# Two-layer network: latent attention with gated convolution, then a recurrent scan

A Trainium2 kernel in Tile, and a series of changes to it. Each change is traced through the code, then its result is given.

Layer 0 projects the normalised tokens into query and key/value latents, attends over eight heads, and runs four 128-channel blocks of a gated 31-tap convolution; layer 1 is a recurrent mixer with its own projections and scan. Most matrix products split each operand into a rounded part and a remainder and add three matmuls per block (`mm3`). The convolution blocks are Python generators (`conv`, `conv2`) that the code steps between other work; their results go to the DRAM tile `cvd`, which `conv_norm` later loads, normalises and stores back. Tiles live in pools in SBUF, PSUM and DRAM; in SBUF and PSUM, tiles of one tag share a fixed number of slots. The framework derives the waits from which instruction reads or writes which tile, and a slot passes on once every access to its earlier tile is finished.

## The kernel

This version passes the check below. Parts that the changes do not touch are left out, as marked.

~~~python
import math
from contextlib import ExitStack
import numpy as np
import concourse.bass as bass
import concourse.tile as tile
from concourse import mybir
F32 = mybir.dt.float32
F32R = mybir.dt.float32r
AF = mybir.ActivationFunctionType
ALU = mybir.AluOpType
AX = mybir.AxisListType
PSUM = bass.MemoryType.PSUM
DRAM = bass.MemoryType.DRAM
P = 128
D = 1024
KB = D // P
NCTX = 256
NLAT = 1024
T = NCTX + NLAT
TT = [(0, 256), (256, 512), (768, 512)]
NTK = T // P
EPS = 1e-6
HID = 2816
NHB = HID // P
QK = 96
NH = 8
CONVW = 31
HP = 400
ISQ = QK ** -0.5
class Ctx:
    pass
def f32(ap):
    return ap.bitcast(F32)
class Kern:
    def __init__(self, tc, I, C, out, dbg=None):
        self.tc, self.nc, self.I, self.C, self.out, self.dbg = tc, tc.nc, I, C, out, dbg or {}
    def dump(self, name, ap):
        if name in self.dbg:
            self.nc.sync.dma_start(self.dbg[name], ap)
    def split(self, hi, lo, src):
        self.nc.scalar.activation(hi, src, AF.Copy)
        return self.nc.vector.tensor_tensor(lo, src, f32(hi), op=ALU.subtract)
    def mm3(self, ps, wh, wl, xh, xl, start, stop):
        mm = self.nc.tensor.matmul
        mm(ps, wh, xh, start=start, stop=False)
        mm(ps, wh, xl, start=False, stop=False)
        mm(ps, wl, xh, start=False, stop=stop)
    def load_w(self, src, k=KB, m=P):
        raw = self.W.tile([P, KB, P], F32, tag="raw", name="raw", bufs=self.wraw)
        hi = self.W.tile([P, KB, P], F32R, tag="whi", name="whi", bufs=self.wbuf)
        lo = self.W.tile([P, KB, P], F32R, tag="wlo", name="wlo", bufs=self.wbuf)
        r, h, l = raw[:, :k, :m], hi[:, :k, :m], lo[:, :k, :m]
        self.nc.sync.dma_start(r, src.rearrange("(k p) m -> p k m", p=P))
        self.split(h, l, r)
        return h, l
    def load_w_rows(self, src):
        n = src.shape[1]
        raw = self.W.tile([P, KB, P], F32, tag="raw", name="raw", bufs=self.wraw)
        hi = self.W.tile([P, KB, P], F32R, tag="whi", name="whi", bufs=self.wbuf)
        lo = self.W.tile([P, KB, P], F32R, tag="wlo", name="wlo", bufs=self.wbuf)
# ... lines 61 to 64 left out
    def setup(self, st):
        nc, tc, I = self.nc, self.tc, self.I
        G = self.G = st.enter_context(tc.tile_pool(name="G", bufs=1, reuse_waits="tile"))
        DR = self.DR = st.enter_context(tc.tile_pool(name="DR", bufs=1, space=DRAM))
        self.ident = G.tile([P, P], F32, name="ident")
        nc.scalar.dma_start(self.ident, self.C["ident"])
        self.ones = G.tile([P, P], F32, name="ones")
        nc.vector.memset(self.ones, 1.0)
        self.eps = G.tile([P, 1], F32, name="eps")
        nc.vector.memset(self.eps, EPS)
        self.silc = G.tile([P, KB, 32], F32, name="silc")
        nc.vector.memset(self.silc, 0.0)
        self.mod = [G.tile([P, 48, 2], F32, tag=f"mod{l}", name=f"mod{l}") for l in range(2)]
        self.gs = G.tile([P, 2, 2, 2, KB], F32, name="gs")
        self.par = {}
    def params(self, *groups):
        nc, tc, I = self.nc, self.tc, self.I
        rows = {
            "A": ["c", "c_ctx", "ada_b", "norm_mix"],
            "B": ["mla_q_norm", "mla_kv_norm", "conv_b", "conv_ln_g", "conv_ln_b", "rw_k_k", "rw_k_a",
                  "rw_w0", "rw_a0", "rw_r_k", "rw_ln_g", "rw_ln_b", "norm_ffn"],
            "C": ["conv_w"],
            "M": ["rw_mu"],
        }
        for g in groups:
            rt = self.G.tile([P, P], F32, tag="rt", name="rt", bufs=1)
            nc.vector.memset(rt, 0.0)
            r = 0
            where = {}
            for nm in rows[g]:
                a = I[nm]
                n = int(np.prod(a.shape)) // P
                sh = list(a.shape)
                if len(sh) == 1:
                    a2 = a.rearrange("(b p) -> b p", p=P)
                elif len(sh) == 2:
                    a2 = a.rearrange("a (b p) -> (a b) p", p=P)
                elif len(sh) == 3:
                    a2 = a.rearrange("a c (b p) -> (a c b) p", p=P)
                elif nm == "rw_r_k":
                    a2 = a.rearrange("a c (h e) d -> (a c h) (e d)", e=2)
                else:
                    a2 = a.rearrange("a c e (b p) -> (a c e b) p", p=P)
                (nc.sync if g == "A" else nc.gpsimd).dma_start(rt[r:r + n, :], a2)
                where[nm] = (r, n)
                r += n
            ps = self.psM.tile([P, 512], F32, tag="m", name="ps")[:, :P]
            nc.tensor.transpose(ps, rt, self.ident)
            ct = self.G.tile([P, P], F32, tag="par" + g, name="par" + g)
            nc.vector.tensor_copy(ct, ps)
            for nm, (r, n) in where.items():
                self.par[nm] = ct[:, r:r + n]
            if g == "A":
                nc.scalar.activation(self.silc[:, :, 0], self.par["c"], AF.Silu)
                nc.scalar.activation(self.silc[:, :, 1], self.par["c_ctx"], AF.Silu)
    def ada(self, l, g0, g1, pool, bufs, psA, psT):
        nc = self.nc
        for g in range(g0, g1):
            pa = psA.tile([P, 512], F32, tag="o", name="ada")[:, :256]
            for kb in range(KB):
                raw = pool.tile([P, D], F32, tag="araw", name="araw", bufs=bufs)
                nc.sync.dma_start(raw, self.I["ada_w"][l][kb * P:(kb + 1) * P, g * D:(g + 1) * D])
                for j in range(4):
                    nc.tensor.matmul(pa[32 * j:32 * j + 32], self.silc[:, kb], raw[:, 256 * j:256 * j + 256], start=kb == 0, stop=kb == KB - 1)
                if kb == KB - 1:
                    rows = pool.tile([P, 256], F32, tag="adr", name="adr", bufs=1)
                    nc.vector.tensor_copy(rows, pa)
                    pt = psT.tile([P, 512], F32, tag="o" if psA is psT else "m", name="adt")
                    for q in range(2):
                        nc.tensor.transpose(pt[:, q * P:(q + 1) * P], rows[:, q * P:(q + 1) * P], self.ident)
                    o = self.mod[l][:, g * 8:g * 8 + 8].rearrange("p (j q) s -> p j q s", q=2)
                    b = self.par["ada_b"][:, l * 48 + g * 8:l * 48 + g * 8 + 8].rearrange("p (j q) -> p j q", q=2)
                    nc.vector.tensor_tensor(o, pt[:, 0:256].rearrange("p (q j x) -> p j q x", q=2, j=4)[:, :, :, 0:2],
                                            b[:, :, :, None].to_broadcast([P, 4, 2, 2]), op=ALU.add)
                yield
# ... lines 140 to 145 left out
    def rstd_bcast(self, src, n, scale, eps, pool, psum, tag="nn", bufs=3):
        nc = self.nc
        nb = n // P
        ps = [psum.tile([P, 512], F32, tag=tag, name="cps", bufs=bufs) for _ in range(nb)]
        for i, x in enumerate(src):
            for b in range(nb):
                nc.tensor.matmul(ps[b][:, 0:2], x[0][:, b * P:(b + 1) * P], self.ones[:, 0:2], start=i == 0, stop=x[1])
        r = pool.tile([P, 4], F32, tag="rstd", name="rstd", bufs=2)
        for b in range(nb):
            nc.scalar.activation(r[:, b:b + 1], ps[b][:, 0:1], AF.Sqrt, bias=eps, scale=scale)
        nc.vector.reciprocal(r[:, :nb], r[:, :nb])
        pb = psum.tile([P, 512], F32, tag=tag, name="cpb", bufs=bufs)
        for b in range(nb):
            nc.tensor.matmul(pb[:, b * P:(b + 1) * P], r[:, b:b + 1].to_broadcast([P, P]), self.ident, start=True, stop=True)
        return pb
    def norm_mod(self, h, l, which, pool, psum):
        nc = self.nc
        s = int(h.shape[2] == NCTX)
        for c0 in range(0, h.shape[2], 256):
            c = slice(c0, c0 + 256)
            def squares():
                for fb in range(0, KB, 2):
                    sq = pool.tile([P, 2, 256], F32, tag="sq", name="sq", bufs=2)
# ... lines 169 to 172 left out
            for fb in range(KB):
                t = pool.tile([P, 256], F32, tag="nt", name="nt", bufs=3)
# ... lines 175 to 177 left out
    def norm_split(self, h, l, which, hi, lo, pool, psum):
        nc = self.nc
        for c, fb, t, sh in self.norm_mod(h, l, which, pool, psum):
            nc.scalar.activation(hi[:, fb, c], t, AF.Identity, bias=sh)
            nc.vector.scalar_tensor_tensor(lo[:, fb, c], t, sh, f32(hi[:, fb, c]), op0=ALU.add, op1=ALU.subtract)
    def load_hT(self, t0, n, dst, pool, psum, xb=4):
        nc = self.nc
        xin = []
        for b in range(n // P):
            x = pool.tile([P, D], F32, tag="xin", name="xin", bufs=xb)
# ... lines 188 to 191 left out
        for fb in range(KB):
            ps = psum.tile([P, 512], F32, tag="nn", name="tps")
# ... lines 194 to 199 left out
    def layer0_mix(self):
        nc, tc, I = self.nc, self.tc, self.I
        self.cvd = self.DR.tile([4, P, T], F32, name="cvd")
        self.o0d = self.DR.tile([4, P, T], F32, name="o0d")
        w_in = I["even_w_in"][0]
        HR = (slice(0, 64), slice(64, 128))
        L = 15 + NCTX + 15 + 15 + NLAT + 15
        with ExitStack() as st:
            pool = lambda s, **k: s.enter_context(tc.tile_pool(reuse_waits="tile", **k))
            psM = pool(st, name="psM", bufs=3, space=PSUM)
            psS = pool(st, name="psS", bufs=2, space=PSUM)
            psO = pool(st, name="psO", bufs=2, space=PSUM)
            self.psM = psM
            left = ExitStack()
            A = pool(left, name="A0", bufs=1)
            ah = A.tile([P, KB, T], F32R, name="ah")
            al = A.tile([P, KB, T], F32R, name="al")
            W = pool(left, name="W0", bufs=1)
            self.W, self.wraw, self.wbuf = W, 2, 2
            with tc.tile_pool(name="T0", bufs=1, side="right", reuse_waits="tile") as tp:
                self.params("A", "B")
                xs = []
                ss = tp.tile([P, NTK], F32, name="ss")
                for b in range(NTK):
                    x = tp.tile([P, D], F32, tag="xin", name="xin", bufs=NTK)
                    r = b * P
                    nc.scalar.dma_start(x, I["ctx"][0][r:r + P] if r < NCTX else I["x"][0][r - NCTX:r - NCTX + P])
                    sq = tp.tile([P, D], F32, tag="sq", name="sq", bufs=1)
# ... lines 228 to 236 left out
                for t0, n in TT:
                    s = int(t0 == 0)
                    for fb in range(KB):
                        ps = psM.tile([P, 512], F32, tag="m", name="tps")
                        for i in range(n // P):
                            nc.tensor.transpose(ps[:, i * P:(i + 1) * P], xs[t0 // P + i][:, fb * P:(fb + 1) * P], self.ident)
                        t = tp.tile([P, 512], F32, tag="nt", name="nt", bufs=3)
# ... lines 244 to 248 left out
            Z = pool(right, name="Z", bufs=1, side="right")
            zh = Z.tile([P, 4, T], F32R, name="zh")
            zl = Z.tile([P, 4, T], F32R, name="zl")
            zr = Z.tile([P, NTK, 32], F32, name="zr")
            rq = Z.tile([P, 2, NTK], F32, name="rq")
            yps = [None] * 4
            def mm_in(ps, w, t0, n):
                for kb in range(KB):
                    self.mm3(ps[:, :n], w[0][:, kb], w[1][:, kb], ah[:, kb, t0:t0 + n], al[:, kb, t0:t0 + n], kb == 0, kb == KB - 1)
            def glu(j):
                yp = yps[j] = Z.tile([P, L], F32, tag="yp", name="yp", bufs=3)
                for a, b in ((0, 15), (15 + NCTX, 45 + NCTX), (45 + NCTX + NLAT, L)):
                    nc.gpsimd.memset(yp[:, a:b], 0.0)
                ws = [self.load_w(w_in[:, c0 + P * j:c0 + P * (j + 1)]) for c0 in (544, 1056)]
                for t0, n in TT:
                    pp = []
                    for w, pq, tg in ((ws[0], psS, "s"), (ws[1], psO, "o")):
                        pp.append(pq.tile([P, 512], F32, tag=tg, name="pg"))
                        mm_in(pp[-1], w, t0, n)
                    o = yp[:, 15 + t0:15 + t0 + n] if t0 == 0 else yp[:, 45 + t0:45 + t0 + n]
                    nc.scalar.activation(o, pp[1][:, :n], AF.Sigmoid)
                    nc.vector.tensor_tensor(o, o, pp[0][:, :n], op=ALU.mult)
            cw = lambda j, w: self.par["conv_w"][:, w * 4 + j:w * 4 + j + 1]
            def conv_out(j, co):
                nc.sync.dma_start(self.cvd[j][:, 0:NCTX], co[:, 0:NCTX])
                nc.sync.dma_start(self.cvd[j][:, NCTX:T], co[:, 30 + NCTX:30 + T])
            def conv(j):
                yp = yps[j]
                co = Z.tile([P, L - 30], F32, tag="co", name="co", bufs=1)
                nc.vector.tensor_scalar(co, yp[:, 0:L - 30], cw(j, 0), self.par["conv_b"][:, j:j + 1], op0=ALU.mult, op1=ALU.add)
                for w in range(1, CONVW):
                    nc.vector.scalar_tensor_tensor(co, yp[:, w:w + L - 30], cw(j, w), co, op0=ALU.mult, op1=ALU.add)
                    yield
                conv_out(j, co)
            def conv2(j):
                yp = yps[j]
                co = E.tile([P, L - 30], F32, tag="co2", name="co2", bufs=1)
                hn = (L - 30) // 2
                for c in (0, hn):
                    nc.scalar.activation(co[:, c:c + hn], yp[:, c:c + hn], AF.Identity, scale=cw(j, 0), bias=self.par["conv_b"][:, j:j + 1])
                for w in range(1, CONVW):
                    for c in (0, hn):
                        pr = E.tile([P, hn], F32, tag="cpr", name="cpr", bufs=2)
                        nc.scalar.activation(pr, yp[:, w + c:w + c + hn], AF.Copy, scale=cw(j, w))
                        nc.gpsimd.tensor_tensor(co[:, c:c + hn], co[:, c:c + hn], pr, op=ALU.add)
                    yield
                conv_out(j, co)
            def steps(gen, k=1000):
                for _ in range(k):
                    next(gen, None)
            with tc.tile_pool(name="T1", bufs=1, side="right", reuse_waits="tile") as tp:
                ada = self.ada(0, 2, 6, tp, 3, psO, psM)
                for j in range(4):
                    wz = self.load_w(w_in[:, P * j:P * (j + 1)])
                    g = self.par["mla_q_norm" if j < 2 else "mla_kv_norm"][:, j % 2:j % 2 + 1]
                    zq2 = tp.tile([P, T], F32, tag="zq2", name="zq2", bufs=2)
                    if j % 2 == 0:
                        zprev = zq2
                    for t0, n in TT:
                        ps = psS.tile([P, 512], F32, tag="s", name="pz")
# ... lines 309 to 316 left out
                    if j % 2 == 1:
                        ps = psM.tile([P, 512], F32, tag="m", name="pr")
# ... lines 319 to 324 left out
                zs = tp.tile([32, T], F32, name="zs")
                for t0, n in TT:
                    ps = psM.tile([P, 512], F32, tag="m", name="pzr")
# ... lines 328 to 331 left out
                pt = psM.tile([P, 512], F32, tag="m", name="pzt")
# ... lines 333 to 337 left out
                self.params("C", "M")
            glu(0)
            B = pool(right, name="PT", bufs=1, side="right")
            gq = B.tile([P, 2, 32], F32, name="gq")
            gc = B.tile([P, 2], F32, name="gc")
# ... lines 343 to 346 left out
            rc = [B.tile([P, NTK, 32], F32, name=f"rc{i}") for i in range(2)]
            rs = [B.tile([P, NTK, 32], F32, name=f"rs{i}") for i in range(2)]
# ... lines 349 to 359 left out
            vts = [B.tile([P, NTK, 192], F32, name="vt0"), None]
            nc.gpsimd.memset(vts[0][:, :, 64:128], 1.0)
            def pair(p, wp, wn):
                vt = vts[p % 2]
                raw, wh, wl = (wp.tile([P, 896], dt, tag=tg, name=tg, bufs=wn).rearrange("p (k m) -> p k m", k=2)
# ... lines 365 to 368 left out
                qk = [B.tile([P, NTK, 2, QK], F32, tag=f"tm{i}", name=f"tm{i}") for i in range(2)]
                for tk in range(NTK):
                    ps = psM.tile([P, 512], F32, tag="m", name="pqkv")
# ... lines 372 to 385 left out
                ss = B.tile([P, 2, NTK * 2], F32, tag="ss", name="ss", bufs=2)
                for i in range(2):
                    t = qk[i].rearrange("p a h d -> p (a h) d")
                    for hf in range(4):
                        sq = B.tile([P, 5, QK], F32, tag="sq", name="sq", bufs=2)
# ... lines 391 to 394 left out
                for i in range(2):
# ... lines 396 to 398 left out
                    r2 = B.tile([P, NTK, 2, 32], F32, tag="r2", name="r2")
# ... lines 400 to 409 left out
            steps(conv(0))
            for j in (1, 2, 3):
                glu(j)
            left.close()
            E = pool(left, name="AE", bufs=1)
            N = pool(left, name="AT", bufs=1)
            vts[1] = N.tile([P, NTK, 192], F32, name="vt1")
            nc.gpsimd.memset(vts[1][:, :, 64:128], 1.0)
            ths = [[N.tile([P, T], F32R, name=f"th{i}{k}") for k in range(2)] for i in range(2)]
            tls = [[N.tile([P, T], F32R, name=f"tl{i}{k}") for k in range(2)] for i in range(2)]
# ... lines 420 to 422 left out
            def head(i, qk):
                h = i % 2
                th, tl = [x[h] for x in ths], [x[h] for x in tls]
                def by_feature(e, t0, n):
                    ps = psM.tile([P, 512], F32, tag="m", name="ptr")
                    for b in range(n // P):
                        nc.tensor.transpose(ps[0:QK, b * P:(b + 1) * P], qk[e][:, t0 // P + b, h], self.ident)
                    g, hi = gc[0:QK, e:e + 1], th[e][0:QK, t0:t0 + n]
                    nc.scalar.activation(hi, ps[0:QK, :n], AF.Copy, scale=g)
                    nc.vector.scalar_tensor_tensor(tl[e][0:QK, t0:t0 + n], ps[0:QK, :n], g, f32(hi), op0=ALU.mult, op1=ALU.subtract)
                for e in (1, 0):
                    for t0, n in TT[1:] + TT[:1]:
                        by_feature(e, t0, n)
            def maxima(i):
                th, tl = [x[i % 2] for x in ths], [x[i % 2] for x in tls]
                mx = N.tile([P, NTK, 3], F32, tag="mx", name="mx", bufs=2)
                mr = N.tile([P, NTK], F32, tag="mr", name="mr", bufs=2)
                for t0, n in TT[1:] + TT[:1]:
                    tks = range(t0 // P, (t0 + n) // P)
                    for tk in tks:
                        for c, (k0, kn) in enumerate(TT if t0 else TT[:1]):
                            ps = psM.tile([P, 512], F32, tag="m", name="ps_m")
                            nc.tensor.matmul(ps[:, :kn], th[0][0:QK, tk * P:(tk + 1) * P], th[1][0:QK, k0:k0 + kn], start=True, stop=True)
                            nc.vector.tensor_reduce(mx[:, tk, c:c + 1] if t0 else mr[:, tk:tk + 1], ps[:, :kn], axis=AX.X, op=ALU.max)
                    if t0:
                        nc.vector.tensor_reduce(mr[:, tks.start:tks.stop], mx[:, tks.start:tks.stop], axis=AX.X, op=ALU.max)
                    ps = psM.tile([P, 512], F32, tag="m", name="pmr")
                    for b, tk in enumerate(tks):
                        nc.tensor.matmul(ps[QK:QK + 1, b * P:(b + 1) * P], mr[:, tk:tk + 1], self.ident, start=True, stop=True)
                    last = self.split(th[0][QK:QK + 1, t0:t0 + n], tl[0][QK:QK + 1, t0:t0 + n], ps[QK:QK + 1, :n])
                return last
            def scores(i, k, t0, n):
                th, tl = [x[i % 2] for x in ths], [x[i % 2] for x in tls]
                ps = psS.tile([P, 512], F32, tag="s", name="ps_s")
                ks = slice(k * P, (k + 1) * P)
                self.mm3(ps[:, :n], th[1][0:QK + 1, ks], tl[1][0:QK + 1, ks], th[0][0:QK + 1, t0:t0 + n], tl[0][0:QK + 1, t0:t0 + n], True, True)
                pt = N.tile([P, 512], F32, tag="pt", name="pt", bufs=7)
                nc.scalar.activation(pt[:, :n], ps[:, :n], AF.Exp, scale=ISQ)
                return pt[:, :n]
            def attend(i):
                p, h = i // 2, i % 2
                vt = vts[p % 2]
                for q0, n, nkb in ((NCTX, 512, NTK), (0, P, 2)):
                    po = psO.tile([P, 512], F32, tag="o", name="po")
                    pn = psO.tile([P, 512], F32, tag="n", name="pn", bufs=1)
                    for k in range(0, nkb, 2):
                        pts = [[scores(i, k + e, q0 + n * b, n) for b in range(2)] for e in range(2)]
                        for e in range(2):
                            for b in range(2):
                                nc.tensor.matmul(po[HR[b], :n], vt[:, k + e, P * h:P * h + 64], pts[e][b], start=k + e == 0, stop=k + e == nkb - 1)
                        for b in range(2):
                            for e in range(2):
                                r = 64 * b + 32 * e
                                nc.tensor.matmul(pn[r:r + 32, :n], vt[:, k + e, 64:96], pts[e][b], start=k == 0, stop=k == nkb - 2)
                    nb = n // 32
                    rt = N.tile([P, 16, 32], F32, tag="rt", name="rt", bufs=1)
                    nc.vector.transpose(out=rt[:, :nb], in_=pn[:, :n].rearrange("p (b c) -> p b c", c=32))
                    rr = N.tile([P, 16], F32, tag="rr", name="rr", bufs=2)
                    for r in range(0, P, 32):
                        nc.vector.tensor_copy(rr[r:r + 32, :nb], rt[r ^ 32:(r ^ 32) + 32, :nb, 0])
                    nc.vector.tensor_tensor(rr[:, :nb], rr[:, :nb], rt[:, :nb, 0], op=ALU.add)
                    nc.vector.reciprocal(rr[:, :nb], rr[:, :nb])
                    nc.vector.transpose(out=rt[:, :nb], in_=rr[:, :nb, None].to_broadcast([P, nb, 32]))
                    ot = N.tile([P, 512], F32, tag="ot", name="ot", bufs=1)
                    nc.vector.tensor_tensor(ot[:, :n], po[:, :n], rt[:, :nb].rearrange("p b c -> p (b c)"), op=ALU.mult)
                    for b in range(2):
                        nc.sync.dma_start(self.o0d[p][HR[h], q0 + n * b:q0 + n * b + n], ot[HR[b], :n])
            eps5 = N.tile([P, 1], F32, name="eps5")
            nc.vector.memset(eps5, 1e-5)
            def conv_norm(t0):
                n = 256
                c = E.tile([P, 4, 256], F32, tag="c", name="c")
                nc.sync.dma_start(c, self.cvd[:, :, t0:t0 + n].rearrange("j p t -> p j t"))
                s = E.tile([P, 4, 256], F32, tag="s", name="s")
                nc.gpsimd.tensor_tensor(s[:, 0:2], c[:, 0:2], c[:, 2:4], op=ALU.add)
                nc.gpsimd.tensor_tensor(s[:, 0], s[:, 0], s[:, 1], op=ALU.add)
                ps = psM.tile([P, 512], F32, tag="m", name="lnm")
                nc.tensor.matmul(ps[:, :n], self.ones, s[:, 0], start=True, stop=True)
                mu = E.tile([P, 256], F32, tag="mu", name="mu")
                nc.scalar.activation(mu, ps[:, :n], AF.Copy, scale=1.0 / 512)
                nc.vector.tensor_tensor(c, c, mu[:, None].to_broadcast([P, 4, n]), op=ALU.subtract)
                nc.scalar.activation(s, c, AF.Square)
                rb = self.rstd_bcast([(s[:, j], j == 3) for j in range(4)], n, 1.0 / 512, eps5, E, psM, "m", 3)
                for j in range(4):
                    nc.vector.scalar_tensor_tensor(c[:, j], c[:, j], self.par["conv_ln_g"][:, j:j + 1], rb[:, :n], op0=ALU.mult, op1=ALU.mult)
                nc.sync.dma_start(self.cvd[:, :, t0:t0 + n].rearrange("j p t -> p j t"), c)
            convs = conv(2), conv2(1), conv2(3)
            SL = ((1000, 0, 0), (0, 1000, 1000), (0, 0, 0), (0, 0, 0), (0, 0, 0))
            CN = {3: (256,), 4: (512,), 5: (0,), 6: (768, 1024)}
            head(0, cur)
            maxima(0)
            for i in range(NH):
# ... lines 515 to 525 left out
                if i < 5:
                    for gen, k in zip(convs, SL[i]):
                        with tc.issue_after(last.ins):
                            steps(gen, k)
# ... lines 530 to 533 left out
    def layer0_out(self, hT, xh, xl, psum, tp):
        nc, tc, I = self.nc, self.tc, self.I
        for ti in (1, 0, 2):
            t0, n = TT[ti]
            c = tp.tile([P, 4, 512], F32, tag="c", name="c", bufs=1)[:, :, :n]
# ... lines 539 to 542 left out
            for j in range(4):
                o = tp.tile([P, 512], F32, tag="o", name="o", bufs=3)[:, :n]
# ... lines 545 to 548 left out
    def mix_out(self, l, wsrc, hT, xh, xl, passes, kbs, psum, rest):
# ... lines 550 to 555 left out
        for k, (tiles, mb) in enumerate(todo):
# ... lines 557 to 559 left out
            for ti in tiles:
                n = hT[ti].shape[2]
                ps = psum.tile([P, 512], F32, tag="mm", name="pw")
# ... lines 563 to 569 left out
    def ffn(self, l, hT, ah, al, order, psum, last):
# ... lines 571 to 575 left out
        GR = 2
        with tc.tile_pool(name=f"FW{l}", bufs=1, side="right", reuse_waits="tile") as W:
            self.W, self.wraw, self.wbuf = W, 2, 4
            for g0 in range(0, NHB, GR):
                gh, gl = [], []
                for i in range(GR):
                    gh.append(W.tile([P, nt], F32R, tag="gh", name="gh", bufs=3))
                    gl.append(W.tile([P, nt], F32R, tag="gl", name="gl", bufs=3))
# ... lines 584 to 588 left out
                    for ti in order:
                        n, a = hT[ti].shape[2], at[ti]
                        pp = []
                        for w in (w1, w3):
                            ps = psum.tile([P, 512], F32, tag="mm", name="pf")
# ... lines 594 to 596 left out
                        sl = W.tile([P, 512], F32, tag="sl", name="sl", bufs=2)
# ... lines 598 to 601 left out
                for ti in order:
                    n, a = hT[ti].shape[2], at[ti]
                    g = self.mod[l][:, 40:48, int(n == NCTX):int(n == NCTX) + 1]
                    for mb in range(KB):
                        ps = psum.tile([P, 512], F32, tag="mm", name="pf2")
# ... lines 607 to 610 left out
    def layer1_proj(self, hT, close_h, LR):
        nc, tc, I, G = self.nc, self.tc, self.I, self.G
        DR = self.DR
        self.kd = DR.tile([KB, P, T], F32, name="kd")
        self.kkd = DR.tile([KB, P, T], F32, name="kkd")
        self.rd = DR.tile([KB, P, NLAT], F32, name="rd")
        self.gd = DR.tile([KB, P, NLAT], F32, name="gd")
        self.vd = DR.tile([T, D], F32, name="vd")
        self.hd = DR.tile([P, KB, NLAT], F32, name="hd")
        self.lod = DR.tile([2, P, 2, T], F32, name="lod")
        mu = self.par["rw_mu"]
        muc = LR.tile([P, 48], F32, name="muc")
# ... lines 623 to 625 left out
        MT = [(256, 256), (512, 256), (768, 256), (1024, 256), (0, 256)]
        pool = lambda s, **k: s.enter_context(tc.tile_pool(reuse_waits="tile", **k))
        with ExitStack() as st:
            A = pool(st, name="A3", bufs=1)
# ... lines 630 to 632 left out
            ap = A.tile([P, KB, T + 4], F32, name="apad")
# ... lines 634 to 636 left out
            N = pool(st, name="N3", bufs=1)
# ... lines 638 to 645 left out
            W = pool(st, name="W3", bufs=1)
            M = pool(st, name="M3", bufs=1)
            self.W, self.wraw, self.wbuf = W, 2, 9
            def mixed(o, i, fb, t0, n=256):
                c, j = col(t0), i * KB + fb
                nc.scalar.activation(o, ap[:, fb, c:c + n], AF.Copy, scale=muc[:, j:j + 1])
                nc.vector.scalar_tensor_tensor(o, ap[:, fb, c - 1:c - 1 + n], mu[:, j:j + 1], o, op0=ALU.mult, op1=ALU.add)
                nc.vector.scalar_tensor_tensor(o, ap[:, fb, c + 1:c + 1 + n], mu[:, 48 + j:49 + j], o, op0=ALU.mult, op1=ALU.add)
            def mix(i, t0):
                mh = M.tile([P, KB, 256], F32R, tag="mh", name="mh", bufs=2)
                ml = M.tile([P, KB, 256], F32R, tag="ml", name="ml", bufs=2)
                for q in range(0, KB, 4):
                    t = M.tile([P, 4, 256], F32, tag="mt", name="mt", bufs=1)
# ... lines 659 to 661 left out
                return mh, ml
            def proj(ps, w, m, cs=slice(None)):
                for kb in range(KB):
                    self.mm3(ps, w[0][:, kb, cs], w[1][:, kb, cs], m[0][:, kb], m[1][:, kb], kb == 0, kb == KB - 1)
            def bank(name):
                return psum.tile([P, 512], F32, tag="mm", name=name)
            def stage():
                return M.tile([P, 4, 256], F32, tag="stg", name="stg", bufs=3)
            def load_lora(name):
                raw = W.tile([P, KB, P], F32, tag="raw", name="raw", bufs=self.wraw)
                hi = W.tile([P, KB, P], F32R, tag="whi", name="whi", bufs=self.wbuf)
                lo = W.tile([P, KB, P], F32R, tag="wlo", name="wlo", bufs=self.wbuf)
# ... lines 674 to 677 left out
            def lora(w, mi, i, t0, n, f):
                ps = psumn.tile([P, 512], F32, tag="nn", name="p3l")
                for kb in range(KB):
                    t = M.tile([P, 256], F32, tag="lt", name="lt", bufs=2)
                    mixed(t, mi, kb, t0)
                    mh = M.tile([P, 256], F32R, tag="lh", name="lh", bufs=3)
                    ml = M.tile([P, 256], F32R, tag="ll", name="ll", bufs=3)
                    self.split(mh, ml, t)
                    self.mm3(ps[:, :n], w[0][:, kb], w[1][:, kb], mh, ml, kb == 0, kb == KB - 1)
                t = M.tile([P, 256], F32, tag="lt", name="lt", bufs=2)
                nc.scalar.activation(t[:, :n], ps[:, :n], f)
                o = M.tile([P, 2, 256], F32R, tag="lod", name="lo", bufs=2)
# ... lines 690 to 696 left out
            K = pool(kp, name="K3", bufs=1)
            hsum = K.tile([P, KB * 16], F32, name="hsum")
# ... lines 699 to 701 left out
            hexp = K.tile([P, 16, 64], F32R, name="hexp")
# ... lines 703 to 705 left out
            for t0, n in MT:
                m = mix(2, t0)
                kst = []
                pss = psum2.tile([P, 512], F32, tag="ss", name="p3s")
                for hf in range(2):
                    stg = stage()
                    kst.append(stg)
                    for q in range(4):
# ... lines 714 to 717 left out
                        sq = N.tile([P, 256], F32, tag="nt", name="ksq", bufs=3)
# ... lines 719 to 721 left out
                rn = K.tile([16, 256], F32, tag="rn", name="rn")
# ... lines 723 to 725 left out
                rh = K.tile([16, 256], F32R, tag="rh", name="rh")
                rl = K.tile([16, 256], F32R, tag="rl", name="rl")
                self.split(rh, rl, rn)
                lora(w1, 1, 0, t0, n, AF.Tanh)
                for mb in range(KB):
                    ps = psumn.tile([P, 512], F32, tag="nn", name="p3b")
# ... lines 732 to 758 left out
            raw = W.tile([P, KB, P], F32, tag="raw", name="raw", bufs=self.wraw)
            hi = W.tile([P, KB, P], F32R, tag="whi", name="whi", bufs=self.wbuf)
            lo = W.tile([P, KB, P], F32R, tag="wlo", name="wlo", bufs=self.wbuf)
# ... lines 762 to 765 left out
            sg = Gp.tile([P, 2, 256], F32, name="sgg")
            nc.vector.memset(sg, 0.0)
            def gate(t0, n):
# ... lines 769 to 773 left out
                sh = N.tile([P, 2, 256], F32R, tag="sq", name="sgh", bufs=2)
                sl = N.tile([P, 2, 256], F32R, tag="sq", name="sgl", bufs=2)
# ... lines 776 to 797 left out
    def layer1_scan(self, R, prepared):
        nc, tc, I = self.nc, self.tc, self.I
        self.od = self.DR.tile([P, KB, NLAT], F32, name="od")
        CE = math.exp(-0.5)
        HR = (slice(0, 64), slice(64, 128))
        pool = lambda s, **k: s.enter_context(tc.tile_pool(reuse_waits="tile", **k))
        with ExitStack() as st:
            U = pool(st, name="U4", bufs=1, side="right")
            pc = pool(st, name="p4c", bufs=1, space=PSUM, side="right")
            prep = ExitStack()
            S = pool(prep, name="S4", bufs=1)
# ... lines 809 to 811 left out
            rst = S.tile([P, 8, 64], F32, name="rst")
            nc.vector.memset(rst, 1.0)
            nc.vector.memset(rst[:, :, 0:1], 0.0)
            kah = S.tile([P, KB], F32, name="kah")
            nc.vector.tensor_copy(kah, self.par["rw_k_a"])
            oka = S.tile([P, KB], F32, name="oka")
            nc.vector.tensor_scalar(oka, kah, -1.0, 2.0, op0=ALU.mult, op1=ALU.add)
            hb = S.tile([P, 2, 16], F32, name="hb")
            for i, nm in enumerate(("rw_w0", "rw_a0")):
                nc.vector.tensor_scalar(hb[:, i], self.par[nm], 0.5, None, op0=ALU.mult)
            srk = S.tile([P, 16, 32], F32, name="srk")
# ... lines 823 to 825 left out
            selh = R.tile([P, 2, 2], F32, name="selh")
            nc.vector.tensor_tensor(selh, self.ident[:, 0:64].rearrange("p (r x) -> p r x", x=32)[:, :, 0:2],
                                    self.ident[:, 64:P].rearrange("p (r x) -> p r x", x=32)[:, :, 0:2], op=ALU.add)
            xid = S.tile([P, 32, 16], F32, name="xid")
            nc.sync.dma_start(xid, self.C["xid"].rearrange("p (r c) -> p r c", r=32))
            lnh = S.tile([P, 1], F32, name="lnh")
            nc.vector.memset(lnh, math.log(0.5))
            gneps = R.tile([P, 1], F32, name="gneps")
            nc.vector.memset(gneps, 6.4e-4)
            sel_ = nc.gpsimd.affine_select
            msk = [S.tile([P, 1, P], F32, name=f"msk{d}") for d in range(2)]
# ... lines 837 to 851 left out
            xcs = [U.tile([P, 16, 64], F32, name=f"xc{i}") for i in range(2)]
            qas = [[U.tile([P, 8, 2, 64], F32, name=f"qa{d}{i}") for i in range(3)] for d in range(2)]
            qzs = [[U.tile([P, 8, 2, 64], F32, name=f"qz{d}{i}") for i in range(2)] for d in range(2)]
            svs = [[U.tile([P, 2, 2, 2, 64], F32, name=f"sv{d}{i}") for i in range(2)] for d in range(2)]
            xs = [U.tile([P, 2, P], F32, name=f"xs{d}") for d in range(2)]
# ... lines 857 to 860 left out
            def pmul(o, a, b):
                nc.gpsimd.tensor_tensor(o, a, b, op=ALU.mult)
            def toks(g):
                return [0, 0] if g == 0 else [NCTX + 256 * (g - 1), NCTX + NLAT - 256 * g]
            def start_quarter(Q):
                q = Ctx()
                q.w2 = [S.tile([P, 2, 2, 256], F32R, tag=f"w2{k}", name=f"w2{k}", bufs=1) for k in "hl"]
                for i, nm in enumerate(("rw_w2", "rw_a2")):
                    w = S.tile([P, 8, 64], F32, tag="t", name="w2r", bufs=2).rearrange("p (d e) s -> p d (e s)", d=2)
# ... lines 870 to 872 left out
                q.cr = [R.tile([P, 256], F32, tag=f"cr{i}", name=f"cr{i}") for i in range(4)]
                q.lg = R.tile([P, 2, 64], F32, tag="lg", name="lg", bufs=2)
# ... lines 875 to 879 left out
            def prep_in(Q, q, g, n):
                lat = g > 0
                done[n] = units = [Ctx(), Ctx()]
                dt = units[0].dt = S.tile([P, 16, 32], F32, tag="dt", name="dt", bufs=1)
                for d, u in enumerate(units):
                    tok = u.tok = toks(g)[d]
                    u.win = []
                    for nm, src, o in (("kw", self.kd, tok), ("kkw", self.kkd, tok), ("rw", self.rd, tok - NCTX)):
                        if nm == "rw" and not lat:
                            continue
                        t = S.tile([P, 8, 64], F32, tag=nm, name=nm, bufs=2)
                        nc.sync.dma_start(t.rearrange("p (q m) s -> p q (m s)", q=2), src[2 * Q:2 * Q + 2, :, o:o + 256].rearrange("q p t -> p q t"))
                        u.win.append(t)
                    c = u.c = S.tile([P, 8, 64], F32, tag="c", name="c", bufs=2)
                    ar = u.ar = S.tile([P, 8, 64], F32, tag="ar", name="ar", bufs=2)
                    lo = S.tile([P, 2, 256], F32R, tag="lo", name="low", bufs=1)
                    nc.sync.dma_start(f32(lo), self.lod[:, :, d, tok:tok + 256].rearrange("i p t -> p i t"))
                    for i, x in enumerate((c, ar)):
                        ps = pz.tile([P, 512], F32, tag="z", name="zps")
# ... lines 899 to 912 left out
                for d, u in enumerate(units):
                    c, ar, kkwin = u.c, u.ar, u.win[1]
                    pp = S.tile([P, 8, 65], F32, tag="pp", name="pp", bufs=2)
                    pi = u.pi = S.tile([P, 8, 64], F32, tag="pi", name="pi", bufs=2)
# ... lines 917 to 920 left out
                    u.pc = U.tile([P, 2, 4], F32, tag=f"pc{d}", name="pcw", bufs=3)
# ... lines 922 to 927 left out
                    t = u.t = S.tile([P, 8, 64], F32, tag="t", name="t", bufs=2)
# ... lines 929 to 931 left out
                    kp = S.tile([P, 8, 64], F32, tag="lo", name="kp", bufs=1)
                    pmul(kp, kkwin, pi)
                    kb = u.kb = S.tile([P, 8, 2, 64], F32, tag="kb", name="kb", bufs=3)
                    nc.vector.scalar_tensor_tensor(kb[:, :, 0], rv(ar), 1.0, rv(kp), op0=ALU.add, op1=ALU.mult)
                yield
                for d, u in enumerate(units):
                    ps = pz.tile([P, 8, 64], F32, tag="z", name="abp")
# ... lines 939 to 943 left out
                    u.ab = S.tile([P, 8, 32], F32, tag="ab", name="ab", bufs=4)
# ... lines 945 to 949 left out
                if lat:
                    for u in units:
# ... lines 952 to 954 left out
                        u.cq = S.tile([P, 8, 64], F32, tag="cq", name="cq", bufs=2)
                        pmul(u.cq, u.t, rw)
            def prep_mat(Q, q, g, units):
# ... lines 958 to 962 left out
                for i in range(2):
                    for d, u in enumerate(units):
                        hw, kb = i ^ d, u.kb
                        l = u.l[hw] = U.tile([P, 2, 4, P], F32, tag=f"l{d}", name="l", bufs=3)
                        for e in range(2):
                            m = 2 * hw + e
                            ps = pk.tile([P, 4, P], F32, tag="k", name="kps")
# ... lines 970 to 973 left out
                        ps = pk.tile([P, 2, 2, P], F32, tag="k", name="tps")
# ... lines 975 to 977 left out
                        u.bk[hw] = U.tile([P, 2, 2, P], F32, tag=f"bk{d}", name="bk", bufs=3)
                        nc.scalar.activation(u.bk[hw], ps, AF.Copy)
                        yield
                if lat:
                    ps = pk.tile([P, 512], F32, tag="k", name="cfp")
# ... lines 983 to 988 left out
            def prep_inv(units, par):
                dt = units[0].dt
                X = S.tile([P, 32, 16], F32, tag="X", name="X", bufs=1)
                nc.gpsimd.tensor_scalar(X, xid, 1.0, 0.0, op0=ALU.mult, op1=ALU.add)
                A = S.tile([P, 32, 32], F32, tag="A", name="A")
                nc.vector.transpose(out=A, in_=dt.rearrange("p u t -> p t u")[:, :, None, :].to_broadcast([P, 32, 2, 16]))
                for k in range(31):
                    n, wd = 31 - k, k // 2 + 1
                    tmp = S.tile([P, 144], F32, tag="tmp", name="tmp", bufs=2)[:, :n * wd].rearrange("p (r c) -> p r c", c=wd)
# ... lines 998 to 1000 left out
                xd = S.tile([P, 16, 2, 16], F32, tag="xd", name="xd")
                nc.vector.transpose(out=xd.rearrange("p c e u -> p c (e u)"), in_=X.rearrange("p r c -> p c r"))
                xt = S.tile([P, 16, 32], F32, tag="xt", name="xt", bufs=1)
# ... lines 1004 to 1010 left out
                gp = pg.tile([P, 16, 32], F32, tag="g", name="gp")
# ... lines 1012 to 1015 left out
                gz = S.tile([P, 16, 32], F32, tag="xd", name="gz")
                for h in range(2):
                    nc.scalar.activation(gz[up(h)], gp[up(h)], AF.Copy)
                gp = pg.tile([P, 16, 32], F32, tag="g", name="gp2")
# ... lines 1020 to 1028 left out
            def load_v(Q, tok, d):
                s = svs[d][nv[d] % 2]
                nv[d] += 1
                nc.sync.dma_start(s[64:128].rearrange("t c q e v -> t c (q e v)"), self.vd[tok:tok + 128, Q * 256:(Q + 1) * 256].rearrange("(c t) f -> t c f", t=64))
                return s
            def start_scan(Q):
                for d in range(2):
                    sc = U.tile([P, 2, 64], F32, tag=f"sc{d}", name="sc", bufs=3)
                    nc.gpsimd.memset(sc, 0.0)
                    cur[d] = (load_v(Q, 0 if d == 0 else 128, d), sc)
            def scan(Q, q, g, units):
                lat = g > 0
                for j in range(4):
                    for d in range(2):
# ... lines 1043 to 1048 left out
                        px = pc.tile([P, 2, 64], F32, tag=f"c{d}", name="px")
# ... lines 1050 to 1056 left out
                        pu = pc.tile([P, P], F32, tag=f"c{d}", name="pu")
# ... lines 1058 to 1061 left out
                        if not (g == 4 and j == 3):
                            ps = pc.tile([P, 2, 64], F32, tag=f"c{d}", name="pss")
# ... lines 1064 to 1071 left out
                            t1 = U.tile([P, 2, 64], F32, tag=f"t1{d}", name="t1", bufs=2)
                            nc.vector.tensor_tensor(t1, ps, sc, op=ALU.add)
                            scn = U.tile([P, 2, 64], F32, tag=f"sc{d}", name="sc", bufs=3)
                            nc.vector.tensor_tensor(scn, t1, u.pc[:, :, m:m + 1].to_broadcast([P, 2, 64]), op=ALU.mult)
                            cur[d] = (svn, scn)
                        if lat:
                            py = pc.tile([P, 2, 64], F32, tag="y", name="py")
# ... lines 1079 to 1084 left out
                            if g <= 2:
                                if win not in q.y:
                                    q.y[win] = R.tile([P, 4, 2, 64], F32, tag="yw", name="yw", bufs=4)
# ... lines 1088 to 1092 left out
            def readout(Q, q, win):
                gt = R.tile([P, 2, 256], F32, tag="gt", name="gt", bufs=1)
# ... lines 1095 to 1097 left out
                gs = R.tile([P, 2, 8], F32, tag="gst", name="gst", bufs=2)
# ... lines 1099 to 1101 left out
                sq = R.tile([P, 8, 64], F32, tag="vy", name="gsq", bufs=1)
                nc.scalar.activation(sq, y, AF.Square)
                nc.vector.tensor_reduce(gs[:, 1], sq, axis=AX.X, op=ALU.add)
                vy = R.tile([P, 4, 2, 64], F32, tag="vy", name="vy", bufs=1)
# ... lines 1106 to 1113 left out
                ps = pc.tile([P, 8], F32, tag="y", name="cfq")
# ... lines 1115 to 1117 left out
                cf = R.tile([P, 8], F32, tag="cfs", name="cfs", bufs=2)
# ... lines 1119 to 1123 left out
                ps = pc.tile([P, 4, 2, 64], F32, tag="y", name="yps")
# ... lines 1125 to 1145 left out
            def adv(g, k=1000):
                for _ in range(k):
                    next(g, None)
# ... lines 1149 to 1174 left out
    def layer1_in(self, xh, xl, tp, fs):
        for ti in range(2):
            for f in fs:
                o = tp.tile([P, 512], F32, tag="o", name="o", bufs=2)
# ... lines 1179 to 1181 left out
        def rest():
            self.layer1_in(xh, xl, tp, range(6, KB))
            for ti in range(2):
                self.nc.sync.dma_start(hT[ti], self.hd[:, :, 512 * ti:512 * ti + 512])
        self.mix_out(1, self.I["rw_wo"][0], hT, xh, xl, ((0,), (1,)), range(KB), psum, rest)
    def store(self, hT):
        nc, tc = self.nc, self.tc
        with tc.tile_pool(name="O6", bufs=3, reuse_waits="tile") as O, tc.tile_pool(name="p6", bufs=4, space=PSUM, reuse_waits="tile") as pp:
            for b in range(NLAT // P):
                o = O.tile([P, D], F32, name="o")
                for f in range(0, KB, 4):
                    ps = pp.tile([P, 512], F32, tag="t", name="t")
# ... lines 1194 to 1200 left out
    def run(self):
        tc = self.tc
        pool = lambda s, **k: s.enter_context(tc.tile_pool(reuse_waits="tile", **k))
        with ExitStack() as st:
# ... lines 1205 to 1208 left out
            def operands(l, sizes):
                X = pool(xs, name=f"X{l}", bufs=1)
                order = (0, 1) if l else (1, 0, 2)
                xs_ = {i: [X.tile([P, KB, sizes[i]], F32R, name=f"x{k}{i}") for k in "hl"] for i in order}
                xh, xl = ([xs_[i][k] for i in range(len(sizes))] for k in range(2))
                return order, xh, xl, pool(ps, name=f"pX{l}", bufs=5, space=PSUM)
            def phase(l, sizes, x, out):
                order, xh, xl, psum = x
                H = pool(hs, name=f"H{l}", bufs=1, side="right")
                hT = [H.tile([P, KB, n], F32, name=f"hT{i}") for i, n in enumerate(sizes)]
                self.W, self.wraw, self.wbuf = pool(ws, name=f"WX{l}", bufs=1, side="right"), 2, 4
                self.nt = pool(ns, name=f"NX{l}", bufs=1)
                with tc.tile_pool(name=f"TX{l}", bufs=1, side="right", reuse_waits="tile") as tp:
                    out(hT, xh, xl, psum, tp)
                ws.close()
                def last():
                    i = len(sizes) - 1
                    self.norm_split(hT[i], l, 1, xh[i], xl[i], self.nt, self.nn)
# ... lines 1227 to 1233 left out
            LR = pool(rs, name="LR", bufs=1)
# ... lines 1235 to 1237 left out
            def prepared():
                x.extend(operands(1, sizes))
                with tc.tile_pool(name="TY", bufs=1, reuse_waits="tile") as tp:
                    self.layer1_in(x[1], x[2], tp, range(6))
# ... lines 1242 to 1248 left out
def host_constants():
    rows = NLAT // 64
    row = np.repeat(np.arange(rows, dtype=np.float32), 64)
    col = np.tile(np.arange(64, dtype=np.float32), rows)
# ... lines 1253 to 1266 left out
_INS = ['x', 'c', 'ctx', 'c_ctx', 'ada_w', 'ada_b', 'norm_mix', 'norm_ffn', 'ffn_w1', 'ffn_w3', 'ffn_w2',
# ... lines 1268 to 1271 left out
def kernel(**inputs):
# ... lines 1273 to 1276 left out
    for name in _INS:
        a = np.ascontiguousarray(inputs[name])
        arrays[f"in_{name}_dram"] = a
        I[name] = nc.dram_tensor(f"in_{name}_dram", list(a.shape), mybir.dt.from_np(a.dtype), kind="ExternalInput").ap()
    for name, a in host_constants().items():
        arrays[f"const_{name}_dram"] = a
        C[name] = nc.dram_tensor(f"const_{name}_dram", list(a.shape), F32, kind="ExternalInput").ap()
    out = nc.dram_tensor("out_0_dram", [1, NLAT, D], F32, kind="ExternalOutput").ap()
# ... lines 1285 to 1289 left out
~~~

## The check

Each version is built for the chip and then run in the instruction-level simulator with its race detector on. The run must end, and the outputs must be finite and agree with the reference within bounds. A version can fail by a data race (a PSUM bank conflict among them), a semaphore race, a deadlock, NaN or inf, wrong values, a read of memory that it has not written, or a refusal by the build. The simulator fills memory that was never written with NaN and refuses most reads of bytes that still belong to an earlier tile. Tile gives a tile its slot at its first write; tiles of one tag take their slots in the order in which the code first writes them, while other ready work may be reordered; a deadlock over slots is found when the kernel is built.

## Change 1, to the kernel above

~~~diff
--- before.py
+++ after.py
@@ -456,7 +456,7 @@
                 ps = psS.tile([P, 512], F32, tag="s", name="ps_s")
                 ks = slice(k * P, (k + 1) * P)
                 self.mm3(ps[:, :n], th[1][0:QK + 1, ks], tl[1][0:QK + 1, ks], th[0][0:QK + 1, t0:t0 + n], tl[0][0:QK + 1, t0:t0 + n], True, True)
-                pt = N.tile([P, 512], F32, tag="pt", name="pt", bufs=7)
+                pt = N.tile([P, 512], F32, tag="pt", name="pt", bufs=9)
                 nc.scalar.activation(pt[:, :n], ps[:, :n], AF.Exp, scale=ISQ)
                 return pt[:, :n]
             def attend(i):
@@ -491,7 +491,7 @@
             nc.vector.memset(eps5, 1e-5)
             def conv_norm(t0):
                 n = 256
-                c = E.tile([P, 4, 256], F32, tag="c", name="c")
+                c = E.tile([P, L - 30], F32, tag="co2", name="c", bufs=1)[:, 0:1024].rearrange("p (j t) -> p j t", j=4)
                 nc.sync.dma_start(c, self.cvd[:, :, t0:t0 + n].rearrange("j p t -> p j t"))
                 s = E.tile([P, 4, 256], F32, tag="s", name="s")
                 nc.gpsimd.tensor_tensor(s[:, 0:2], c[:, 0:2], c[:, 2:4], op=ALU.add)
~~~

The change raises `pt` in `scores` from seven buffers to nine and makes `c` in `conv_norm` a 1024-column view of a tile under the tag `co2`, which `conv2` also uses. Two things are to be checked: whether the single `co2` slot is released by `conv2` before `conv_norm` first writes `c`, and whether the pools `AE` and `AT` together still fit in SBUF.

`conv2` makes `co` under tag `co2` with `bufs=1` and shape `[P, L - 30]`, which is 1340 − 30 = 1310 columns. The new `c` asks for the same tag, pool, shape and count. `SL` runs `conv2(1)` and then `conv2(3)` to their ends at `i` = 1, with 30 yields each against 1000 steps, and `CN` starts `conv_norm` at `i` = 3. The slot's first writes therefore come as `conv2(1)`, `conv2(3)`, then five `c` tiles. Each `co` is last read by the two stores of `conv_out`, which need nothing from any `c`, so the load into `c` has a wait that ends. Each later `c` waits for the previous store back to `cvd`. Of each `c` tile only columns 0 to 1023 are written and read.

`AE` loses tag `c`, 4 × 256 × 4 = 4096 B per partition. `AT` gains two `pt` tiles of 512 × 4 = 2048 B, also 4096 B. Both pools are opened on `left`, so their sum is unchanged and still fits, and two more `pt` slots only loosen waits.

Verdict: it passes the check.

Result: the version passed the check.

## Change 2, to the kernel above

~~~diff
--- before.py
+++ after.py
@@ -282,17 +282,19 @@
                 conv_out(j, co)
             def conv2(j):
                 yp = yps[j]
-                co = E.tile([P, L - 30], F32, tag="co2", name="co2", bufs=1)
                 hn = (L - 30) // 2
                 for c in (0, hn):
-                    nc.scalar.activation(co[:, c:c + hn], yp[:, c:c + hn], AF.Identity, scale=cw(j, 0), bias=self.par["conv_b"][:, j:j + 1])
-                for w in range(1, CONVW):
-                    for c in (0, hn):
-                        pr = E.tile([P, hn], F32, tag="cpr", name="cpr", bufs=2)
+                    co = Z.tile([P, hn], F32, tag="co2", name="co2", bufs=1)
+                    nc.scalar.activation(co, yp[:, c:c + hn], AF.Identity, scale=cw(j, 0), bias=self.par["conv_b"][:, j:j + 1])
+                    for w in range(1, CONVW):
+                        pr = Z.tile([P, hn], F32, tag="cpr", name="cpr", bufs=2)
                         nc.scalar.activation(pr, yp[:, w + c:w + c + hn], AF.Copy, scale=cw(j, w))
-                        nc.gpsimd.tensor_tensor(co[:, c:c + hn], co[:, c:c + hn], pr, op=ALU.add)
-                    yield
-                conv_out(j, co)
+                        nc.gpsimd.tensor_tensor(co, co, pr, op=ALU.add)
+                        yield
+                    for d0, d1, s0 in ((0, NCTX, 0), (NCTX, T, 30)):
+                        a, b = max(d0, c - s0), min(d1, c + hn - s0)
+                        if a < b:
+                            nc.sync.dma_start(self.cvd[j][:, a:b], co[:, a + s0 - c:b + s0 - c])
             def steps(gen, k=1000):
                 for _ in range(k):
                     next(gen, None)
@@ -506,8 +508,6 @@
                 for j in range(4):
                     nc.vector.scalar_tensor_tensor(c[:, j], c[:, j], self.par["conv_ln_g"][:, j:j + 1], rb[:, :n], op0=ALU.mult, op1=ALU.mult)
                 nc.sync.dma_start(self.cvd[:, :, t0:t0 + n].rearrange("j p t -> p j t"), c)
-            convs = conv(2), conv2(1), conv2(3)
-            SL = ((1000, 0, 0), (0, 1000, 1000), (0, 0, 0), (0, 0, 0), (0, 0, 0))
             CN = {3: (256,), 4: (512,), 5: (0,), 6: (768, 1024)}
             head(0, cur)
             maxima(0)
@@ -523,10 +523,6 @@
                 if i < 6:
                     for _ in self.ada(1, i, i + 1, E, 2, psO, psO):
                         pass
-                if i < 5:
-                    for gen, k in zip(convs, SL[i]):
-                        with tc.issue_after(last.ins):
-                            steps(gen, k)
                 for t0 in CN.get(i, ()):
                     conv_norm(t0)
             left.close()
~~~

The change rewrites `conv2` to work in two half-width passes with `co2` and `cpr` in `Z`, and removes `convs`, `SL` and the loop that stepped them. Two things are to be checked: whether all four blocks of `cvd` are written before `conv_norm` reads them, and whether the column ranges that `conv2` stores from its two halves cover `cvd[j]` exactly.

The writers of `cvd` before the norm are `conv_out`, called from `conv`, and the new stores inside `conv2`. Both functions are generators, so nothing in them runs until `steps` calls `next`. After the diff the one call that does so is `steps(conv(0))`; the loop over `zip(convs, SL[i])` is gone, and with it `conv(2)`, `conv2(1)` and `conv2(3)`. Block `cvd[0]` is written; `cvd[1]`, `cvd[2]` and `cvd[3]` are not. `CN` calls `conv_norm(256)` first, at `i` = 3, and its `nc.sync.dma_start(c, self.cvd[:, :, t0:t0 + n].rearrange("j p t -> p j t"))` takes all four blocks. Three of them are unwritten DRAM, which is NaN, and no wait can help where no write exists.

The ranges are right. With `hn` = 655, the half `c` = 0 stores columns 0:256 from `co[0:256]` and 256:625 from `co[286:655]`. The half `c` = 655 has an empty first range and stores 625:1280 from `co[0:655]`. They cover 0:1280 once, but this code is never executed.

Verdict: it produces NaN or inf.

Result: the version produced NaN or inf.

~~~text
NonfiniteError: cvd_71 has 98304 nan elements, 75%
~~~

## Change 3, to the kernel above

This one passes the check and is taken as given; a later change starts from it.

~~~diff
--- before.py
+++ after.py
@@ -256,7 +256,7 @@
                 for kb in range(KB):
                     self.mm3(ps[:, :n], w[0][:, kb], w[1][:, kb], ah[:, kb, t0:t0 + n], al[:, kb, t0:t0 + n], kb == 0, kb == KB - 1)
             def glu(j):
-                yp = yps[j] = Z.tile([P, L], F32, tag="yp", name="yp", bufs=3)
+                yp = yps[j] = Z.tile([P, L], F32, tag="yp", name="yp", bufs=2)
                 for a, b in ((0, 15), (15 + NCTX, 45 + NCTX), (45 + NCTX + NLAT, L)):
                     nc.gpsimd.memset(yp[:, a:b], 0.0)
                 ws = [self.load_w(w_in[:, c0 + P * j:c0 + P * (j + 1)]) for c0 in (544, 1056)]
@@ -282,23 +282,29 @@
                 conv_out(j, co)
             def conv2(j):
                 yp = yps[j]
-                co = E.tile([P, L - 30], F32, tag="co2", name="co2", bufs=1)
                 hn = (L - 30) // 2
                 for c in (0, hn):
-                    nc.scalar.activation(co[:, c:c + hn], yp[:, c:c + hn], AF.Identity, scale=cw(j, 0), bias=self.par["conv_b"][:, j:j + 1])
-                for w in range(1, CONVW):
-                    for c in (0, hn):
-                        pr = E.tile([P, hn], F32, tag="cpr", name="cpr", bufs=2)
+                    co = Z.tile([P, hn], F32, tag="co2", name="co2", bufs=1)
+                    nc.scalar.activation(co, yp[:, c:c + hn], AF.Identity, scale=cw(j, 0), bias=self.par["conv_b"][:, j:j + 1])
+                    for w in range(1, CONVW):
+                        pr = Z.tile([P, hn], F32, tag="cpr", name="cpr", bufs=2)
                         nc.scalar.activation(pr, yp[:, w + c:w + c + hn], AF.Copy, scale=cw(j, w))
-                        nc.gpsimd.tensor_tensor(co[:, c:c + hn], co[:, c:c + hn], pr, op=ALU.add)
-                    yield
-                conv_out(j, co)
+                        nc.gpsimd.tensor_tensor(co, co, pr, op=ALU.add)
+                        yield
+                    for d0, d1, s0 in ((0, NCTX, 0), (NCTX, T, 30)):
+                        a, b = max(d0, c - s0), min(d1, c + hn - s0)
+                        if a < b:
+                            nc.sync.dma_start(self.cvd[j][:, a:b], co[:, a + s0 - c:b + s0 - c])
             def steps(gen, k=1000):
                 for _ in range(k):
                     next(gen, None)
+            glu(0)
+            self.params("C", "M")
             with tc.tile_pool(name="T1", bufs=1, side="right", reuse_waits="tile") as tp:
                 ada = self.ada(0, 2, 6, tp, 3, psO, psM)
                 for j in range(4):
+                    if j == 2:
+                        glu(1)
                     wz = self.load_w(w_in[:, P * j:P * (j + 1)])
                     g = self.par["mla_q_norm" if j < 2 else "mla_kv_norm"][:, j % 2:j % 2 + 1]
                     zq2 = tp.tile([P, T], F32, tag="zq2", name="zq2", bufs=2)
@@ -335,8 +341,9 @@
                 nc.vector.tensor_copy(zr, pt[:, 0:32 * NTK].rearrange("p (a d) -> p a d", d=32))
                 for _ in ada:
                     pass
-                self.params("C", "M")
-            glu(0)
+            convs = conv(0), conv2(1), conv(2), conv2(3)
+            steps(convs[0])
+            steps(convs[1])
             B = pool(right, name="PT", bufs=1, side="right")
             gq = B.tile([P, 2, 32], F32, name="gq")
             gc = B.tile([P, 2], F32, name="gc")
@@ -387,7 +394,7 @@
                 for i in range(2):
                     t = qk[i].rearrange("p a h d -> p (a h) d")
                     for hf in range(4):
-                        sq = B.tile([P, 5, QK], F32, tag="sq", name="sq", bufs=2)
+                        sq = B.tile([P, 5, QK], F32, tag="sq", name="sq", bufs=1)
                         nc.scalar.activation(sq, t[:, hf * 5:hf * 5 + 5], AF.Square)
                         nc.vector.tensor_reduce(ss[:, i, hf * 5:hf * 5 + 5], sq, axis=AX.X, op=ALU.add)
                 nc.scalar.activation(ss, ss, AF.Sqrt, bias=self.eps, scale=1.0 / QK)
@@ -407,9 +414,10 @@
                     nc.vector.tensor_tensor(x, x, r2, op=ALU.add)
                 return qk
             cur, nxt = pair(0, W, 2), None
-            steps(conv(0))
-            for j in (1, 2, 3):
-                glu(j)
+            glu(2)
+            steps(convs[2])
+            glu(3)
+            steps(convs[3])
             left.close()
             E = pool(left, name="AE", bufs=1)
             N = pool(left, name="AT", bufs=1)
@@ -506,8 +514,6 @@
                 for j in range(4):
                     nc.vector.scalar_tensor_tensor(c[:, j], c[:, j], self.par["conv_ln_g"][:, j:j + 1], rb[:, :n], op0=ALU.mult, op1=ALU.mult)
                 nc.sync.dma_start(self.cvd[:, :, t0:t0 + n].rearrange("j p t -> p j t"), c)
-            convs = conv(2), conv2(1), conv2(3)
-            SL = ((1000, 0, 0), (0, 1000, 1000), (0, 0, 0), (0, 0, 0), (0, 0, 0))
             CN = {3: (256,), 4: (512,), 5: (0,), 6: (768, 1024)}
             head(0, cur)
             maxima(0)
@@ -523,10 +529,6 @@
                 if i < 6:
                     for _ in self.ada(1, i, i + 1, E, 2, psO, psO):
                         pass
-                if i < 5:
-                    for gen, k in zip(convs, SL[i]):
-                        with tc.issue_after(last.ins):
-                            steps(gen, k)
                 for t0 in CN.get(i, ()):
                     conv_norm(t0)
             left.close()
~~~

## Change 4, to the kernel above

~~~diff
--- before.py
+++ after.py
@@ -87,7 +87,7 @@
             "M": ["rw_mu"],
         }
         for g in groups:
-            rt = self.G.tile([P, P], F32, tag="rt", name="rt", bufs=1)
+            rt = self.G.tile([P, P], F32, tag="rt", name="rt", bufs=2)
             nc.vector.memset(rt, 0.0)
             r = 0
             where = {}
@@ -206,7 +206,7 @@
         L = 15 + NCTX + 15 + 15 + NLAT + 15
         with ExitStack() as st:
             pool = lambda s, **k: s.enter_context(tc.tile_pool(reuse_waits="tile", **k))
-            psM = pool(st, name="psM", bufs=3, space=PSUM)
+            psM = pool(st, name="psM", bufs=4, space=PSUM)
             psS = pool(st, name="psS", bufs=2, space=PSUM)
             psO = pool(st, name="psO", bufs=2, space=PSUM)
             self.psM = psM
@@ -451,42 +451,30 @@
                         nc.tensor.matmul(ps[QK:QK + 1, b * P:(b + 1) * P], mr[:, tk:tk + 1], self.ident, start=True, stop=True)
                     last = self.split(th[0][QK:QK + 1, t0:t0 + n], tl[0][QK:QK + 1, t0:t0 + n], ps[QK:QK + 1, :n])
                 return last
-            def scores(i, k, t0, n):
-                th, tl = [x[i % 2] for x in ths], [x[i % 2] for x in tls]
-                ps = psS.tile([P, 512], F32, tag="s", name="ps_s")
-                ks = slice(k * P, (k + 1) * P)
-                self.mm3(ps[:, :n], th[1][0:QK + 1, ks], tl[1][0:QK + 1, ks], th[0][0:QK + 1, t0:t0 + n], tl[0][0:QK + 1, t0:t0 + n], True, True)
-                pt = N.tile([P, 512], F32, tag="pt", name="pt", bufs=7)
-                nc.scalar.activation(pt[:, :n], ps[:, :n], AF.Exp, scale=ISQ)
-                return pt[:, :n]
             def attend(i):
                 p, h = i // 2, i % 2
                 vt = vts[p % 2]
-                for q0, n, nkb in ((NCTX, 512, NTK), (0, P, 2)):
+                th, tl = [x[h] for x in ths], [x[h] for x in tls]
+                for t0, n in TT[1:] + TT[:1]:
+                    nkb = 2 if t0 == 0 else NTK
                     po = psO.tile([P, 512], F32, tag="o", name="po")
-                    pn = psO.tile([P, 512], F32, tag="n", name="pn", bufs=1)
-                    for k in range(0, nkb, 2):
-                        pts = [[scores(i, k + e, q0 + n * b, n) for b in range(2)] for e in range(2)]
-                        for e in range(2):
-                            for b in range(2):
-                                nc.tensor.matmul(po[HR[b], :n], vt[:, k + e, P * h:P * h + 64], pts[e][b], start=k + e == 0, stop=k + e == nkb - 1)
-                        for b in range(2):
-                            for e in range(2):
-                                r = 64 * b + 32 * e
-                                nc.tensor.matmul(pn[r:r + 32, :n], vt[:, k + e, 64:96], pts[e][b], start=k == 0, stop=k == nkb - 2)
+                    for k in range(nkb):
+                        ps = psS.tile([P, 512], F32, tag="s", name="ps_s")
+                        ks = slice(k * P, (k + 1) * P)
+                        self.mm3(ps[:, :n], th[1][0:QK + 1, ks], tl[1][0:QK + 1, ks], th[0][0:QK + 1, t0:t0 + n], tl[0][0:QK + 1, t0:t0 + n], True, True)
+                        pt = N.tile([P, 512], F32, tag="pt", name="pt", bufs=5)
+                        nc.scalar.activation(pt[:, :n], ps[:, :n], AF.Exp, scale=ISQ)
+                        nc.tensor.matmul(po[:, :n], vt[:, k, 64 * h:64 * h + 128], pt[:, :n], start=k == 0, stop=k == nkb - 1)
+                    a, o = HR[h], HR[1 - h]
+                    rt = N.tile([P, 16, 32], F32, tag="rt", name="rt", bufs=2)
                     nb = n // 32
-                    rt = N.tile([P, 16, 32], F32, tag="rt", name="rt", bufs=1)
-                    nc.vector.transpose(out=rt[:, :nb], in_=pn[:, :n].rearrange("p (b c) -> p b c", c=32))
+                    nc.vector.transpose(out=rt[o, :nb], in_=po[o, :n].rearrange("p (b c) -> p b c", c=32))
                     rr = N.tile([P, 16], F32, tag="rr", name="rr", bufs=2)
-                    for r in range(0, P, 32):
-                        nc.vector.tensor_copy(rr[r:r + 32, :nb], rt[r ^ 32:(r ^ 32) + 32, :nb, 0])
-                    nc.vector.tensor_tensor(rr[:, :nb], rr[:, :nb], rt[:, :nb, 0], op=ALU.add)
-                    nc.vector.reciprocal(rr[:, :nb], rr[:, :nb])
-                    nc.vector.transpose(out=rt[:, :nb], in_=rr[:, :nb, None].to_broadcast([P, nb, 32]))
-                    ot = N.tile([P, 512], F32, tag="ot", name="ot", bufs=1)
-                    nc.vector.tensor_tensor(ot[:, :n], po[:, :n], rt[:, :nb].rearrange("p b c -> p (b c)"), op=ALU.mult)
-                    for b in range(2):
-                        nc.sync.dma_start(self.o0d[p][HR[h], q0 + n * b:q0 + n * b + n], ot[HR[b], :n])
+                    nc.vector.reciprocal(rr[o, :nb], rt[o, :nb, 0])
+                    nc.vector.transpose(out=rt[o, :nb], in_=rr[o, :nb, None].to_broadcast([64, nb, 32]))
+                    ot = N.tile([P, 512], F32, tag="ot", name="ot", bufs=2)
+                    nc.vector.tensor_tensor(ot[a, :n], po[a, :n], rt[o, :nb].rearrange("p b c -> p (b c)"), op=ALU.mult)
+                    nc.sync.dma_start(self.o0d[p][a, t0:t0 + n], ot[a, :n])
             eps5 = N.tile([P, 1], F32, name="eps5")
             nc.vector.memset(eps5, 1e-5)
             def conv_norm(t0):
@@ -502,7 +490,7 @@
                 nc.scalar.activation(mu, ps[:, :n], AF.Copy, scale=1.0 / 512)
                 nc.vector.tensor_tensor(c, c, mu[:, None].to_broadcast([P, 4, n]), op=ALU.subtract)
                 nc.scalar.activation(s, c, AF.Square)
-                rb = self.rstd_bcast([(s[:, j], j == 3) for j in range(4)], n, 1.0 / 512, eps5, E, psM, "m", 3)
+                rb = self.rstd_bcast([(s[:, j], j == 3) for j in range(4)], n, 1.0 / 512, eps5, E, psM, "m", 4)
                 for j in range(4):
                     nc.vector.scalar_tensor_tensor(c[:, j], c[:, j], self.par["conv_ln_g"][:, j:j + 1], rb[:, :n], op0=ALU.mult, op1=ALU.mult)
                 nc.sync.dma_start(self.cvd[:, :, t0:t0 + n].rearrange("j p t -> p j t"), c)
~~~

The change folds `scores` into `attend`, takes values and row sums from one matmul into `po`, drops `pn`, and alters several buffer counts. Two things are to be checked: whether the slice of `vt` puts values on `po[a]` and sums on `po[o]`, so that multiplying by `rt[o]` normalises each query, and whether `psM`, `psS` and `psO` together fit in eight PSUM banks.

`vt` holds ones in columns 64:128, and by the removed slice `P * h:P * h + 64` the values of head 0 in 0:64 and of head 1 in 128:192. The new slice `64 * h:64 * h + 128` is 0:128 for `h` = 0 and 64:192 for `h` = 1. Columns of the stationary operand become output partitions, so values land on `HR[h]`, which is `a`, and sums on `HR[1 - h]`, which is `o`. Every row of `po[o]` carries the same sums. The 32×32 block transpose puts query 32b + p at `rt[p, b, :]`, the reciprocal takes column 0, and the second transpose lays 1/sum along the query axis in every row. The multiply reads `po[a]` from PSUM and `rt[o]` from SBUF; the Trainium skill's PSUM page allows one PSUM tensor input.

Each `[P, 512]` F32 tile is 2 KiB, one bank. Tags `m`, `s` and `o` take 4 + 2 + 2 = 8, and `n` is gone. `rstd_bcast` now passes 4, matching `psM`. In `AT`, `pt` frees 4096 B while `rt` and `ot` add 2048 B each; the second `rt` of `params` adds 512 B to `G`.

Verdict: it passes the check.

Result: the version passed the check.

## Change 5, on top of change 3

~~~diff
--- before.py
+++ after.py
@@ -414,10 +414,9 @@
                     nc.vector.tensor_tensor(x, x, r2, op=ALU.add)
                 return qk
             cur, nxt = pair(0, W, 2), None
-            glu(2)
-            steps(convs[2])
-            glu(3)
-            steps(convs[3])
+            steps(conv(0))
+            for j in (1, 2, 3):
+                glu(j)
             left.close()
             E = pool(left, name="AE", bufs=1)
             N = pool(left, name="AT", bufs=1)
~~~

The change replaces the calls `glu(2)`, `steps(convs[2])`, `glu(3)` and `steps(convs[3])` with `steps(conv(0))` followed by `glu(1)`, `glu(2)` and `glu(3)`. Two things are to be checked: whether the tile in `yps[0]` still owns its `yp` slot when `conv(0)` reads it here, and whether every block of `cvd` that `conv_norm` loads has been written by `conv` or `conv2`.

At this point two `yp` tiles exist, from `glu(0)` and from the `glu(1)` inside `T1`, and the tag has `bufs=2`, so no third tile has been written. `steps(conv(0))` makes a fresh generator that reads `yps[0]`, and it stands before the new `glu(1)`, whose memset is the first write of a third tile. `yps[0]` therefore still owns its slot, and `cvd[0]` is merely stored a second time with the same values.

`cvd[0]` comes from `steps(convs[0])` and `cvd[1]` from `steps(convs[1])`. `convs` also holds `conv(2)` and `conv2(3)`, but a generator's body runs only under `next`, and the diff deletes `steps(convs[2])` and `steps(convs[3])`. The version it starts from has no later loop that steps them. `glu(2)` and `glu(3)` fill `yp` tiles that no convolution reads, and `cvd[2]` and `cvd[3]` get no store. `CN` calls `conv_norm(256)` at `i` = 3; its load of `self.cvd[:, :, t0:t0 + n]` takes all four blocks, and two of them are unwritten DRAM, filled with NaN.

Verdict: it produces NaN or inf.

Result: the version produced NaN or inf.

~~~text
NonfiniteError: cvd_71 has 65536 nan elements, 50%
~~~
